# A change to a kernel

A Trainium2 kernel in Tile. Each change is traced through the code before it is run; then its result is given, and at the end why.

## The inputs

From the reference program:

~~~python
D_MODEL = 1024
BATCH = 1
SEQ = 256
DEPTH = 2
N_A_LAYERS = DEPTH // 2
N_B_LAYERS = DEPTH - N_A_LAYERS
MEM_TOKENS = 256
D_FF = 2816
HEAD_DIM = 64
MEM_HEADS = 4
MEM_WIDTH = MEM_HEADS * HEAD_DIM
MLSTM_HEADS = 4
MLSTM_HEAD_DIM = 192
MLSTM_WIDTH = MLSTM_HEADS * MLSTM_HEAD_DIM
MLSTM_CHUNK = 128
CONV_WIDTH = 4
DILATED_GROUPS = ((128, 1), (512, 4), (2048, 16))
HEADS_PER_GROUP = 4
N_DIL_HEADS = HEADS_PER_GROUP * len(DILATED_GROUPS)
DIL_WIDTH = N_DIL_HEADS * HEAD_DIM
A_IN_WIDTH = 4 * MLSTM_WIDTH + 2 * MLSTM_HEADS + MEM_WIDTH
B_IN_WIDTH = DIL_WIDTH + MEM_WIDTH
NUM_BUCKETS = 32
MAX_DISTANCE = 2048
RMS_EPS = 1e-6
NEG_INF = -1e30
ATTN_SCALE = HEAD_DIM ** -0.5
kernel_name = 'yoco_mlstm_dilated_macaron_hybrid'
_drawn_inputs = setup_inputs
def setup_inputs(seed: int = 0) -> dict:
    key = jax.random.key(seed)
    ks = iter(jax.random.split(key, 40))
    nrm = lambda shape, scale: jax.random.normal(next(ks), shape, jnp.float32) * scale
    gain = lambda shape: 1.0 + nrm(shape, 0.02)
    D, F = D_MODEL, D_FF
    return {
        'x': nrm((BATCH, SEQ, D), 1.0),
        'mem': nrm((BATCH, MEM_TOKENS, D), 1.0),
        'ffn1_norm': gain((DEPTH, D)),
        'ffn1_w_gate': nrm((DEPTH, D, F), D ** -0.5),
        'ffn1_w_up': nrm((DEPTH, D, F), D ** -0.5),
        'ffn1_w_down': nrm((DEPTH, F, D), F ** -0.5),
        'ffn2_norm': gain((DEPTH, D)),
        'ffn2_w_gate': nrm((DEPTH, D, F), D ** -0.5),
        'ffn2_w_up': nrm((DEPTH, D, F), D ** -0.5),
        'ffn2_w_down': nrm((DEPTH, F, D), F ** -0.5),
        'mix_norm': gain((DEPTH, D)),
        'mem_norm': gain((DEPTH, D)),
        'w_mem_kv': nrm((DEPTH, D, 2 * MEM_WIDTH), D ** -0.5),
        'mem_q_norm': gain((DEPTH, HEAD_DIM)),
        'mem_k_norm': gain((DEPTH, HEAD_DIM)),
        'a_w_in': nrm((N_A_LAYERS, D, A_IN_WIDTH), D ** -0.5),
        'a_conv': nrm((N_A_LAYERS, CONV_WIDTH, 2 * MLSTM_WIDTH), CONV_WIDTH ** -0.5),
        'a_gate_bias': jnp.concatenate([nrm((N_A_LAYERS, MLSTM_HEADS), 0.1),
                                        3.0 + nrm((N_A_LAYERS, MLSTM_HEADS), 0.5)], axis=-1),
        'a_h_norm': gain((N_A_LAYERS, MLSTM_HEADS, MLSTM_HEAD_DIM)),
        'a_w_out': nrm((N_A_LAYERS, MLSTM_WIDTH + MEM_WIDTH, D), (MLSTM_WIDTH + MEM_WIDTH) ** -0.5),
        'b_w_q': nrm((N_B_LAYERS, D, B_IN_WIDTH), D ** -0.5),
        'b_q_norm': gain((N_B_LAYERS, HEAD_DIM)),
        'b_w_out': nrm((N_B_LAYERS, DIL_WIDTH + MEM_WIDTH, D), (DIL_WIDTH + MEM_WIDTH) ** -0.5),
        'kv_norm': gain((D,)),
        'w_kv': nrm((D, 2 * DIL_WIDTH), D ** -0.5),
        'kv_k_norm': gain((HEAD_DIM,)),
        'rel_bias': nrm((NUM_BUCKETS, N_DIL_HEADS), 0.3),
    }
def setup_inputs(seed=0):
    import zlib
    import numpy as np
    out = dict(_drawn_inputs(seed))
    spreads = {}
    factors = {'ffn1_norm': 4.447,
     'ffn2_norm': 5.416,
     'mix_norm': 3.933,
     'mem_norm': 8.0,
     'mem_q_norm': 8.0,
     'mem_k_norm': 8.0,
     'a_h_norm': 6.461,
     'b_q_norm': 8.0,
     'kv_norm': 8.0,
     'kv_k_norm': 8.0,
     'rel_bias': 2.822}
    for name, (base, spread) in spreads.items():
        noise = np.random.default_rng([zlib.crc32(name.encode()), seed]).standard_normal(out[name].shape)
        drawn = base * np.exp(spread * noise) if base else spread * noise
        out[name] = __import__('jax').numpy.asarray(drawn.astype(out[name].dtype))
    for name, factor in factors.items():
        out[name] = (out[name] * factor).astype(out[name].dtype)
    return out
~~~

## The kernel

This version passes the check below. Parts that the changes do not touch are left out, as marked.

~~~python
from contextlib import ExitStack
import numpy as np
import concourse.bass as bass
import concourse.tile as tile
from concourse import mybir
F32 = mybir.dt.float32
F32R = mybir.dt.float32r
BF16 = mybir.dt.bfloat16
AF = mybir.ActivationFunctionType
ALU = mybir.AluOpType
AX = mybir.AxisListType
PSUM = bass.MemoryType.PSUM
DRAM = bass.MemoryType.DRAM
P = 128
D = 1024
NK = D // P
FF = 2816
FB = 256
NB = FF // FB
EPS = 1e-6
NEG = -1e30
DK = 192
MW = 768
GROUPS = ((128, 1), (512, 4), (2048, 16))
RING = 8
RAW = 6
AHEAD = 3
SLACK = 0.8
LATER = 1.5
EARLY = 0.0
FIRST = 4
TAIL = 3
START = 0.0
A_ORDER = (6, 7, 0, 1, 2, 3, 4, 5)
B_ORDER = (0, 2, 4, 6, 7, 1, 3, 5)
def kper(layer, which, b):
    return 1 if (layer, which, b) == (0, 1, 0) else 2
def _stream():
    units = []
    def proj(key, name, index, cols, each):
        k = 0
        while k < NK:
            n = min(each, NK - k)
            width = n * sum(b - a for _, a, b in cols)
            units.append((key + (k,), (name, index, cols, k, n), width))
            k += n
    def rows(key, name, index, order):
        for c in order:
            units.append((key + (c,), (name, index, None, c, 1), D))
    def ffn(layer, which):
        g, u, d = (f"ffn{which}_w_{s}" for s in ("gate", "up", "down"))
        def gu(b):
            lo, hi = b * FB, (b + 1) * FB
            proj(("gu", layer, which, b), None, layer, ((g, lo, hi), (u, lo, hi)), kper(layer, which, b))
        def dn(b):
            for c in range(2):
                units.append((("dn", layer, which, b, c), (d, layer, None, 2 * b + c, 1), D))
        gu(0)
        for b in range(1, NB - 1):
            gu(b)
            if b < NB - 2:
                dn(b - 1)
        gu(NB - 1)
        for b in range(NB - 3, NB):
            dn(b)
    def single(key, name, index, lo, hi, kper):
        proj(key, None, index, ((name, lo, hi),), kper)
    def memory(layer):
        units.append((("memT", layer, 0), None, 0))
        units.append((("memT", layer, 1), None, 0))
        single(("mkv", layer), "w_mem_kv", layer, 0, 512, 2)
    ffn(0, 1)
    single(("a", "gq"), "a_gq", None, 0, 264, 3)
    for key, lo in (("q0", 0), ("k0", MW), ("v0", 2 * MW), ("mem", None),
                    ("q1", 384), ("k1", MW + 384), ("v1", 2 * MW + 384),
                    ("o0", 3 * MW), ("o1", 3 * MW + 384)):
        if lo is None:
            memory(0)
        else:
            single(("a", key), "a_w_in", 0, lo, lo + 384, 2)
    rows(("ao",), "a_w_out", 0, A_ORDER)
    ffn(0, 2)
    for b in range(3):
        single(("kv", b), "w_kv", None, b * 512, (b + 1) * 512, 2)
    memory(1)
    ffn(1, 1)
    for b in range(2):
        single(("bq", b), "b_w_q", 0, b * 512, (b + 1) * 512, 2)
    rows(("bo",), "b_w_out", 0, B_ORDER)
    ffn(1, 2)
    return units
def _pack(units, w):
    parts = []
    for _, src, _ in units:
        if src is None:
            continue
        name, index, cols, k, n = src
        if cols is None:
            a = w[name][index] if index is not None else w[name]
            parts.append(a[k * P:(k + 1) * P, :].reshape(-1))
            continue
        pieces = []
        for cname, lo, hi in cols:
            a = w[cname][index] if index is not None else w[cname]
            pieces.append(a[k * P:(k + n) * P, lo:hi].reshape(n, P, hi - lo))
        parts.append(np.concatenate(pieces, axis=2).transpose(1, 0, 2).reshape(-1))
    return np.concatenate(parts)
def _bucket(dist):
    max_exact = 16
    d_f = np.maximum(dist, 1).astype(np.float32)
    large = max_exact + (np.log(d_f / np.float32(max_exact)) / np.float32(np.log(2048 / max_exact))
                         * np.float32(16)).astype(np.int32)
    large = np.minimum(large, 31)
    return np.where(dist < max_exact, dist, large)
# ... lines 115 to 129 left out
def _rev(ap):
    a = [list(e) for e in ap.ap]
    step, n = a[-1]
    a[-1] = [-step, n]
    return bass.AP(ap.tensor, ap.offset + (n - 1) * step, a)
class _Model:
    COST = {"scalar": (0.03, 0.9e-3), "vector": (0.07, 1.04e-3), "gpsimd": (0.24, 0.8e-3)}
    SAME = {"scalar": 0.1, "vector": 0.12, "gpsimd": 0.1, "tensor": 0.0, "sync": 0.0}
    CROSS = {("tensor", "scalar"): 0.2, ("tensor", "vector"): 0.2, ("scalar", "vector"): 0.13,
# ... lines 139 to 141 left out
    TABLES = {AF.Silu: "silu", AF.Exp: "exp", AF.Ln: "ln", AF.Sigmoid: "sigmoid"}
    def __init__(self):
        self.clock = {"scalar": 0.6, "vector": 0.6, "gpsimd": 0.6, "tensor": 0.6, "sync": 1.6}
        self.marks = {}
        self.slots = {}
        self.banks = set()
        self.table = None
        self.latest = 0.0
        self.window, self.columns, self.fast = 0, 0.0, False
    @staticmethod
    def span(ap):
        a = ap.ap
        lo = ap.offset % a[0][0] if a[0][0] else ap.offset
        hi = lo + 1
        for step, n in a[1:]:
            if step < 0:
                lo += step * (n - 1)
            else:
                hi += step * (n - 1)
        return ap.tensor.name, lo, hi
    def ready(self, ap, write=False, engine=None):
        name, lo, hi = self.span(ap)
        base, marks = self.marks.get(name, (0.0, ()))
        return max([base] + [t + self.lag(e, engine, w) for l, h, t, w, e in marks
                             if l < hi and lo < h and (w or write)
                             or name in self.banks and e != engine and not (w or write)])
    def lag(self, before, engine, written=True):
        if before == engine:
            return self.SAME[engine] if written else 0.0
        return self.CROSS.get((before, engine), 0.25)
    def mark(self, ap, t, write, engine):
        name, lo, hi = self.span(ap)
        if name not in self.marks:
            return
        base, marks = self.marks[name]
        marks = [m for m in marks if not (lo <= m[0] and m[1] <= hi and m[2] <= t and write >= m[3])]
        self.marks[name] = (base, marks + [(lo, hi, t, write, engine)])
    def tile(self, key, bufs, t, bank=False):
        held = self.slots.setdefault(key, [])
        base = 0.0
        if len(held) >= bufs:
            old = held.pop(0)
            b, marks = self.marks.pop(old, (0.0, ()))
            base = max([b] + [m[2] + 0.2 for m in marks])
        held.append(t.tensor.name)
        if bank:
            self.banks.add(t.tensor.name)
        self.marks[t.tensor.name] = (base, [])
    def free(self, key, bufs):
        held = self.slots.get(key, [])
        if len(held) < bufs:
            return 0.0
        b, marks = self.marks.get(held[0], (0.0, ()))
        return max([b] + [m[2] + 0.2 for m in marks])
    def product(self, columns, cycles, rows, outs, ins):
        window = 10.24 / 3
        at = max([self.ready(a, False, "tensor") for a in ins] +
                 [self.ready(a, True, "tensor") for a in outs] + [self.clock["tensor"]])
        i = int(at / window)
        if i != self.window:
            self.fast = i == self.window + 1 and self.columns >= 3060
            self.window, self.columns = i, 0.0
        self.columns += columns * rows / P
        self.run("tensor", cycles / (2400 if self.fast else 1200) + 0.0027, outs, ins)
    def run(self, engine, cost, outs, ins, delay=0.0):
        at = max([self.ready(a, False, engine) for a in ins] +
                 [self.ready(a, True, engine) for a in outs] + [0.0])
        start = max(self.clock[engine], at)
        end = start + cost
        self.clock[engine] = end
        end += delay
        for a in ins:
            self.mark(a, end, False, engine)
        for a in outs:
            self.mark(a, end, True, engine)
        self.latest = max(self.latest, end)
class _Engine:
    def __init__(self, model, name, engine):
        self.model, self.name, self.engine = model, name, engine
    def __getattr__(self, method):
        call, model, name = getattr(self.engine, method), self.model, self.name
# ... lines 223 to 250 left out
class _Pool:
    def __init__(self, model, pool, bufs, bank):
        self.model, self.pool, self.bufs, self.bank = model, pool, bufs, bank
    def tile(self, shape, dtype, tag=None, bufs=None, name=None):
        kw = {k: v for k, v in (("tag", tag), ("bufs", bufs)) if v is not None}
        t = self.pool.tile(shape, dtype, name=name, **kw)
        self.model.tile((id(self), tag or name), bufs or self.bufs, t[:], self.bank)
        return t
class _Engines:
    def __init__(self, model, nc):
        for name in ("scalar", "vector", "gpsimd", "sync"):
            setattr(self, name, _Engine(model, name, getattr(nc, name)))
FREE = "free"
class _Chain:
    def __init__(self, steps, ready):
        self.steps, self.ready = steps, ready
        self.done, self.busy, self.free = False, False, False
class _Kernel:
    def __init__(self, tc, ctx, io, out, units):
        self.model = _Model()
        self.tc, self.nc, self.io, self.out = tc, _Engines(self.model, tc.nc), io, out
        self.pe = tc.nc.tensor
        self.units = units
        self.index = {u[0]: i for i, u in enumerate(units)}
        self.offset = []
        off = 0
        for _, src, width in units:
            self.offset.append(off)
            off += P * width
        self.tiles = {}
# ... lines 281 to 285 left out
        self.raw = {}
# ... lines 287 to 290 left out
        def pool(name, bufs=1, **kw):
            return self.pool(ctx, name, bufs, **kw)
# ... lines 293 to 296 left out
        self.work = pool("work", 2)
# ... lines 298 to 300 left out
        self.acc = pool("acc", 4, space=PSUM)
        self.dram = pool("dram", space=DRAM)
        self.banks = {"tp": self.tp, "acc": self.acc}
        self.held = {"tp": 0, "acc": 0}
    def pool(self, ctx, name, bufs=1, **kw):
        p = ctx.enter_context(self.tc.tile_pool(name=name, bufs=bufs, **kw))
        return _Pool(self.model, p, bufs, kw.get("space") == PSUM)
    @property
    def now(self):
        return self.model.clock["tensor"]
    def spawn(self, steps):
        c = _Chain(steps, self.now)
        self.side.append(c)
        return c
    def step(self, c):
        model = self.model
        outer, model.latest = model.latest, 0.0
        c.busy = True
        self.nested += 1
        try:
            delay = next(c.steps)
            if delay == FREE:
                c.free, delay = True, 0.0
            c.ready = max(model.latest, c.ready) + (delay or 0.0)
        except StopIteration:
            c.done = c.free = True
            self.side.remove(c)
        c.busy = False
        self.nested -= 1
        model.latest = max(outer, model.latest)
    def earliest(self):
        return min((c for c in self.side if not c.busy), key=lambda c: c.ready, default=None)
    def until(self, t):
        while True:
            c = self.earliest()
            w = self.unit_ready()
            if min(w, c.ready if c else 1e9) > max(t, self.now):
                return
            if c is None or w < c.ready:
                self.emit_unit()
            else:
                self.step(c)
    def tick(self):
        self.until(0.0)
    def finish(self, *chains):
        for c in chains:
            while c is not None and not c.done:
                e = self.earliest() if not self.nested else c
                self.step(c if c.ready <= e.ready else e)
    def wait(self, *chains):
        for c in chains:
            while not c.done:
                self.model.latest = max(self.model.latest, c.ready + 0.01)
                yield
    def when(self, *aps):
        self.model.latest = max([self.model.latest] + [self.model.ready(a) for a in aps])
        yield
    def psum(self, pool, shape, name):
        p, waited = self.banks[pool], 0.0
        while True:
            if self.held[pool] >= p.bufs:
                yield 0.05
                continue
            t = self.model.free((id(p), pool), p.bufs) - EARLY
            if t <= max(self.now, waited):
                break
            waited = t
            self.model.latest = max(self.model.latest, t)
            yield
        self.held[pool] += 1
        return p.tile(shape, F32, tag=pool, name=name)
    def leave(self, pool):
        self.held[pool] -= 1
    def load_unit(self):
        i, self.loaded = self.loaded, self.loaded + 1
        _, src, width = self.units[i]
        if src is None:
            return
        raw = self.rawp.tile([P, 1024], F32, tag="raw", name=f"raw{i}")
        o = self.offset[i]
        self.nc.sync.dma_start(raw[:, :width],
                               self.io["wts"][o:o + P * width].rearrange("(p w) -> p w", p=P))
        self.raw[i] = raw
    def emit_unit(self):
        i, self.next = self.next, self.next + 1
        key, src, width = self.units[i]
        hi = self.ring.tile([P, 1024], F32R, tag="hi", name=f"hi{i}")
        lo = self.ring.tile([P, 1024], F32R, tag="lo", name=f"lo{i}")
        def steps(raw):
            self.nc.scalar.copy(hi[:, :width], raw[:, :width])
            yield
            self.nc.vector.tensor_tensor(lo[:, :width], raw[:, :width],
                                         hi.bitcast(F32)[:, :width], ALU.subtract)
            self.running.remove(c)
            self.loads()
        if src is None:
            c = self.spawn(self.memory_unit(key[2], hi, lo))
        else:
            while self.loaded <= i:
                self.room()
                self.load_unit()
            c = self.spawn(steps(self.raw.pop(i)))
            self.running.append(c)
            self.step(c)
        self.tiles[i] = (hi, lo, c)
    def loads(self):
        while self.loaded < len(self.units) and len(self.raw) + len(self.running) < RAW:
            self.load_unit()
    def room(self):
        while len(self.raw) + len(self.running) >= RAW:
            self.finish(self.running[0])
    def unit_ready(self):
        i = self.next
        if i >= min(len(self.units), self.freed + RING):
            return 1e9
        if self.units[i][1] is None:
            return 0.0
        self.loads()
        if i not in self.raw:
            return 1e9
        model = self.model
        at = max(model.ready(self.raw[i][:, :self.units[i][2]]),
                 model.free((id(self.ring), "hi"), RING), model.free((id(self.ring), "lo"), RING))
        if i - self.freed < AHEAD:
            return at
        return max(at, model.clock["scalar"] - SLACK, model.clock["vector"] - SLACK)
    def get(self, *key):
        i = self.index[key]
        while self.next <= i:
            assert self.next < self.freed + RING, key
            self.emit_unit()
        hi, lo, chain = self.tiles[i]
        self.finish(chain)
        return hi, lo
    def release(self, *key):
        i = self.index[key]
        self.used[i] += 1
        while self.freed < len(self.units) and \
                self.used[self.freed] == (2 if self.units[self.freed][1] else 1):
            self.tiles.pop(self.freed)
            self.freed += 1
    def matmul(self, out, lhsT, rhs, start, stop):
        self.pe.matmul(out, lhsT=lhsT, rhs=rhs, start=start, stop=stop)
        n = out.free_size()
        columns = n if lhsT.dtype == F32R else 4 * n
        self.model.product(columns, max(columns, 4 * lhsT.free_size()) if columns > n else n,
                           lhsT.partition_size(), [out], [lhsT, rhs])
    def transpose(self, out, in_, ident):
        self.pe.transpose(out, in_, ident)
        self.model.product(2 * P, 2 * P, P, [out], [in_])
    def mm3(self, ps, x, w, start, stop):
        (xh, xl), (wh, wl) = x, w
        self.matmul(ps, xh, wl, start, False)
        self.matmul(ps, xh, wh, False, False)
        self.matmul(ps, xl, wh, False, stop)
        self.tick()
    def split(self, hi, lo, src):
        self.nc.scalar.copy(hi, src)
        yield
        self.nc.vector.tensor_tensor(lo, src, hi.bitcast(F32), ALU.subtract)
    def rpow(self, ss, n, scale):
        nc = self.nc
        e = self.small.tile([P, 16], F32, tag="rpe", name="rp_e")
        r = self.small.tile([P, 16], F32, tag="rpr", name="rp_r")
        nc.gpsimd.tensor_scalar(e[:, :n], ss, scale, EPS, ALU.mult, ALU.add)
        nc.gpsimd.tensor_tensor(r[:, :n], e[:, :n], self.mhalf[:, :n], ALU.pow)
        return r
    def rms(self, src, out, later=LATER):
        nc = self.nc
        yield from self.when(src)
        yield later
        ss = self.small.tile([P, 2], F32, tag="ss", name="ss")
        for h in range(2):
            junk = self.work.tile([P, 512], BF16, tag="junk", name="junk")
            nc.scalar.activation(junk, src[:, h * 512:(h + 1) * 512], AF.Square, scale=1.0 / 32.0,
                                 accum_out=ss[:, h:h + 1])
        yield
        nc.gpsimd.tensor_scalar(out, ss[:, 0:1], ss[:, 1:2], EPS, ALU.add, ALU.add)
        nc.gpsimd.tensor_tensor(out, out, self.mhalf[:, 0:1], ALU.pow)
    def transposed(self, src, hi, lo, chunks, gain=None):
        nc = self.nc
        ps = yield from self.psum("tp", [P, 4, P], "tps")
# ... lines 483 to 499 left out
    def xt_tiles(self, t):
        hi = self.keep.tile([P, NK, P], F32R, tag=f"xh{t}", name=f"xh{t}")
        lo = self.keep.tile([P, NK, P], F32R, tag=f"xl{t}", name=f"xl{t}")
        return hi, lo
    def norm(self, t, h, gain, later):
        if h == 0:
            self.xT[t] = self.xt_tiles(t)
        else:
            yield from self.wait(self.normed[t][0])
        yield from self.when(self.x[t][:, h * 512:(h + 1) * 512])
        if later:
            yield later
        yield from self.transposed(self.x[t], *self.xT[t], [4 * h + j for j in range(4)], gain)
    def then(self, gain, old=False, later=0.0):
        def after(t, h):
            self.normed[t] = self.normed[t][:1] if h else []
            self.normed[t].append(self.spawn(self.norm(t, h, self.gains[gain], t * later)))
            if h and not old:
                self.rstd[t] = self.keep.tile([P, 1], F32, tag=f"rstd{t}", bufs=2, name="rstd")
                self.stats[t] = self.spawn(self.rms(self.x[t], self.rstd[t], LATER + later))
        return after
    def head_norm(self, src, n, out, rstd):
        nc = self.nc
        sq = self.work.tile([P, 512], F32, tag="sq", name="sq")
        nc.scalar.activation(sq[:, :n * 64], src, AF.Square, scale=rstd)
        yield
        ss = self.small.tile([P, 8], F32, tag="hss", name="hss")
# ... lines 527 to 535 left out
    def query_rms(self, src, n, q, out, rstd):
        nc = self.nc
        sq = self.work.tile([P, 512], F32, tag="sq", name="sq")
        nc.scalar.activation(sq[:, :n * 64], src, AF.Square, scale=rstd)
        nc.vector.tensor_scalar(q, src, rstd, None, ALU.mult)
        yield FREE
        ss = self.small.tile([P, 8], F32, tag="hss", name="hss")
        nc.vector.tensor_reduce(ss[:, :n], sq[:, :n * 64].rearrange("p (h e) -> p h e", e=64),
                                AX.X, ALU.add)
        nc.gpsimd.tensor_scalar(ss[:, :n], ss[:, :n], 64 * EPS, None, ALU.add)
        nc.gpsimd.tensor_tensor(out, ss[:, :n], self.mhalf[:, :n], ALU.pow)
    def memory_load(self, layer):
        self.mem_gain = self.gains[7 + layer]
        self.mem_tiles = []
        for m in range(2):
            mt = self.work.tile([P, D], F32, tag="mem", name="mt")
            self.nc.sync.dma_start(mt, self.io["mem"][0, m * P:(m + 1) * P, :])
            self.mem_tiles.append(mt)
            if layer == 0:
                self.mem_stats[m] = self.spawn(self.rms(mt, self.mem_rstd[m]))
    def memory_unit(self, m, hi, lo):
        mt = self.mem_tiles[m]
        yield from self.when(mt)
        h3, l3 = (a.rearrange("p (k t) -> p k t", k=NK) for a in (hi, lo))
        for h in range(2):
            yield from self.transposed(mt, h3, l3, [4 * h + j for j in range(4)], self.mem_gain)
            if h == 0:
                yield
    def project(self, ps, x, key, n, kper):
        for k in range(0, NK, kper):
            if isinstance(x, int):
                self.finish(*self.normed[x][:1 if k + kper <= 4 else 2])
            hi, lo = self.xT[x] if isinstance(x, int) else x
            wh, wl = self.get(*key, k)
            self.until(max(self.model.ready(a) for a in (wl, lo[:, k:min(k + kper, NK), :])))
            for j in range(min(kper, NK - k)):
                s = slice(j * n, (j + 1) * n)
                self.mm3(ps, (hi[:, k + j, :], lo[:, k + j, :]), (wh[:, s], wl[:, s]),
                         k + j == 0, k + j == NK - 1)
            self.release(*key, k)
            self.tick()
    def block(self, x, key, n, kper, after):
        b = self.bank
        self.bank = 1 - b
        c = self.holder[b]
        while c is not None and not c.free:
            e = self.earliest()
            self.step(c if c.ready <= e.ready else e)
        ps = self.mm.tile([P, 512], F32, tag="mm", name=str(key[0]) + "ps")
        self.project(ps[:, :n], x, key, n, kper)
        self.holder[b] = self.spawn(after(ps))
        self.tick()
        return self.holder[b]
    def ffn(self, layer, which, after):
        nc = self.nc
        acc = [[self.acc.tile([P, 512], F32, tag="acc", name=f"acc{t}{h}") for h in range(2)]
               for t in range(2)]
        chains, hT = {}, {}
        def hidden(b, t):
            def steps(ps):
                yield from self.wait(self.stats[t])
                rstd = self.rstd[t]
                sil = self.work.tile([P, FB], F32, tag="ta", bufs=4, name="sil")
                nc.scalar.activation(sil, ps[:, :FB], AF.Silu, scale=rstd)
                yield
                h = self.work.tile([P, FB], F32, tag="ta", bufs=4, name="h")
                nc.vector.scalar_tensor_tensor(h, ps[:, FB:], rstd, sil, ALU.mult, ALU.mult)
                yield FREE
                tp = yield from self.psum("tp", [P, 512], "tph")
                for c in range(2):
                    self.transpose(tp[:, c * P:(c + 1) * P], h[:, c * P:(c + 1) * P], self.ident)
                yield
                hh = self.work.tile([P, FB], F32R, tag="hh", bufs=5, name="hh")
                hl = self.work.tile([P, FB], F32R, tag="hl", bufs=5, name="hl")
                yield from self.split(hh, hl, tp[:, :FB])
                self.leave("tp")
                hT[b, t] = (hh, hl)
            return steps
        def gu(b, t):
            chains[b, t] = self.block(t, ("gu", layer, which, b), 512, kper(layer, which, b), hidden(b, t))
        def dn(b, t):
            self.finish(chains.pop((b, t)))
            hh, hl = hT.pop((b, t))
            last = b == NB - 1
            pairs = [(c, h) for h in range(2) for c in range(2)] if last else \
                    [(c, h) for c in range(2) for h in range(2)]
            for n, (c, h) in enumerate(pairs):
                wh, wl = self.get("dn", layer, which, b, c)
                self.until(max(self.model.ready(a) for a in (wl, hl)))
                s = slice(c * P, (c + 1) * P)
                f = slice(h * 512, (h + 1) * 512)
                self.mm3(acc[t][h], (hh[:, s], hl[:, s]), (wh[:, f], wl[:, f]),
                         b == 0 and c == 0, last and c == 1)
                if last and n % 2:
                    nc.vector.scalar_tensor_tensor(self.x[t][:, f], acc[t][h], 0.5, self.x[t][:, f],
                                                   ALU.mult, ALU.add)
                    after(t, h)
                if h == 1:
                    self.release("dn", layer, which, b, c)
                self.tick()
        for b in range(NB - 1):
            for t in range(2):
                gu(b, t)
            if 0 < b < NB - 2:
                for t in range(2):
                    dn(b - 1, t)
        gu(NB - 1, 0)
        dn(NB - 3, 0)
        gu(NB - 1, 1)
        dn(NB - 2, 0)
        dn(NB - 1, 0)
        for b in range(NB - 3, NB):
            dn(b, 1)
    def memory_kv(self, layer, pool):
        nc = self.nc
        kmT = pool.tile([P, 2, 256], F32, tag="kmT", name="kmT")
        vm = pool.tile([P, 2, 256], F32, tag="vm", name="vm")
        mk = self.mk[layer]
        chains = []
        def keys(m):
            def steps(ps):
                kn = self.work.tile([P, 512], F32, tag="kn", name="kn")
                yield from self.wait(self.mem_stats[m])
                rstd = self.mem_rstd[m]
                nc.scalar.activation(vm[:, m, :], ps[:, 256:], AF.Copy, scale=rstd)
                yield from self.head_norm(ps[:, :256], 4, kn[:, :256], rstd)
                tp = yield from self.psum("tp", [P, 4, P], "tpk")
                for c in range(2):
                    self.transpose(tp[:, c, :], kn[:, c * P:(c + 1) * P], self.ident)
                yield
                nc.scalar.activation(kmT[:, :, m * P:(m + 1) * P], tp[:, :2, :], AF.Copy, scale=mk)
                self.leave("tp")
# ... lines 668 to 674 left out
    def memory_attn(self, qT, rq, mem, dst):
        nc = self.nc
        kmT, vm, chains = mem
        yield from self.wait(*chains)
        yield from self.when(kmT, vm, *qT)
        rq = rq.rearrange("p (c j) -> p j c", j=2)
        turned = []
        for j in range(2):
# ... lines 683 to 687 left out
            nm = self.small.tile([P, 2], F32, tag="nm", name="nm")
# ... lines 689 to 691 left out
            both = self.work.tile([P, 2, 512], F32, tag="mem", name="mp")
            p = both[:, 0, :].rearrange("p (c m) -> p c m", c=2)
            pT = both[:, 1, :].rearrange("p (b t) -> p b t", b=4)
            den = self.small.tile([P, 2], F32, tag="den", name="den")
# ... lines 696 to 721 left out
        self.leave("acc")
    def out_part(self, key, t, acc, haT, order, chunks, after=None):
        nc = self.nc
        last = chunks[-1] == order[-1]
# ... lines 726 to 742 left out
    def mixer_a(self, after):
        nc, io = self.nc, self.io
        with ExitStack() as ctx:
            mp = self.pool(ctx, "ma")
            convw = mp.tile([P, 12, 4], F32, name="convw")
            nc.sync.dma_start(convw, io["conv"])
            gbias = mp.tile([P, 8], F32, name="gbias")
            gb = io["a_gate_bias"][0]
            nc.sync.dma_start(gbias, bass.AP(gb.tensor, gb.offset, [[0, P], [1, 8]]))
            hgain = mp.tile([P, MW], F32, name="hgain")
# ... lines 753 to 755 left out
            vx = mp.tile([P, 2, 4, DK + 1], F32, name="vx")
            nc.gpsimd.memset(vx[:, :, :, DK:DK + 1], 1.0)
            qT = [mp.tile([P, 3, 256], F32, name=f"qT{i}") for i in range(2)]
            kT = [mp.tile([P, 3, 256], F32, name=f"kT{i}") for i in range(2)]
            qmT = [mp.tile([P, 2, P], F32, name=f"qmT{t}") for t in range(2)]
            rq = [mp.tile([P, 4], F32, name=f"rqa{t}") for t in range(2)]
            haM = [[mp.tile([P, 2, P], F32R, name=f"ham{t}{i}") for i in range(2)]
                   for t in range(2)]
            g = mp.tile([P, 2, 8], F32, name="g")
            ab = mp.tile([P, 2, 4], F32, name="ab")
            nlf = mp.tile([P, 2, 4], F32, name="nlf")
            uT = mp.tile([4, 256], F32, name="uT")
            ncg = mp.tile([4, 256], F32, name="ncg")
            uc = mp.tile([P, 2, 8], F32, name="uc")
            em = mp.tile([P, 2, 4], F32, name="em")
            ha = [mp.tile([P, MW], F32, name=f"ha{t}") for t in range(2)]
            def query(t):
                def steps(ps):
                    yield from self.wait(self.stats[t])
                    rstd = self.rstd[t]
                    nc.vector.scalar_tensor_tensor(g[:, t, :], ps[:, 256:264], rstd, gbias,
                                                   ALU.mult, ALU.add)
                    qn = self.work.tile([P, 512], F32, tag="kn", name="qn")
                    yield from self.query_rms(ps[:, :256], 4, qn[:, :256], rq[t], rstd)
                    yield
                    tp = yield from self.psum("tp", [P, 4, P], "tpq")
                    for c in range(2):
                        self.transpose(tp[:, c, :], qn[:, c * P:(c + 1) * P], self.ident)
                    yield
                    nc.scalar.activation(qmT[t], tp[:, :2, :], AF.Copy, scale=mq)
                    self.leave("tp")
# ... lines 787 to 819 left out
            def conv(pre, base, dst):
                yield from self.when(*pre)
                y = mp.tile([P, 3, 256], F32, tag="y", bufs=2, name="y")
# ... lines 823 to 837 left out
            def qk(name, base, dst, between=lambda t: None):
                pre = []
                def copy(t):
                    def steps(ps):
                        pr = self.work.tile([P, 384], F32, tag="ta", bufs=4, name="pre")
                        nc.scalar.activation(pr, ps[:, :384], AF.Copy, scale=self.rstd[t])
                        pre.append(pr)
                        yield
                    return steps
# ... lines 847 to 851 left out
            def vproj(pair):
                def copy(t):
                    def steps(ps):
                        nc.scalar.activation(vx[:, t, 2 * pair:2 * pair + 2, 0:DK],
                                             ps[:, :384].rearrange("p (h e) -> p h e", h=2),
                                             AF.Copy, scale=self.rstd[t])
                        yield
                    return steps
                for t in range(2):
                    c = self.block(t, ("a", f"v{pair}"), 384, 2, copy(t))
                self.finish(c)
            def head(h, wait):
# ... lines 864 to 867 left out
                e = self.work.tile([P, 384], F32, tag="hh", bufs=5, name="e")
# ... lines 869 to 879 left out
                yield
                yield from self.wait(*wait)
                yield from self.when(kT[pair], qT[pair], e)
                ps = yield from self.psum("acc", [P, 512], "sc")
# ... lines 884 to 890 left out
                w = self.work.tile([P, 384], F32, tag="hl", bufs=5, name="w")
# ... lines 892 to 901 left out
                den = self.small.tile([P, 2], F32, tag="dn", name="dn")
                nd = self.small.tile([P, 2], F32, tag="dn2", name="nd")
# ... lines 904 to 907 left out
                hm = self.work.tile([P, 2, DK], F32, tag="hh", bufs=5, name="hm")
# ... lines 909 to 912 left out
                ss = self.small.tile([P, 2], F32, tag="ss", name="ssh")
                for t in range(2):
                    junk = self.work.tile([P, 512], BF16, tag="junk", name="junk")
# ... lines 916 to 920 left out
                for t in range(2):
                    nc.vector.scalar_tensor_tensor(ha[t][:, f], hm[:, t, :], r[:, t:t + 1],
                                                   hgain[:, f], ALU.mult, ALU.mult)
            def heads(pair, wait):
                return [self.spawn(head(2 * pair + j, wait)) for j in range(2)]
            def oproj(pair, t, wait):
                def gated(t):
                    def steps(ps):
                        sg = self.work.tile([P, 384], F32, tag="ta", bufs=4, name="sg")
                        nc.scalar.activation(sg, ps[:, :384], AF.Sigmoid, scale=self.rstd[t])
                        yield from self.wait(*wait)
                        f = slice(pair * 384, (pair + 1) * 384)
                        nc.vector.tensor_tensor(ha[t][:, f], ha[t][:, f], sg, ALU.mult)
                        yield
                    return steps
                return self.block(t, ("a", f"o{pair}"), 384, 2, gated(t))
            def turned(t, parts):
                for chunks, waits in parts:
                    yield from self.wait(*waits)
                    yield from self.when(*[ha[t][:, c * P:(c + 1) * P] for c in chunks])
                    yield from self.transposed(ha[t], *haTt[t], chunks)
                    yield
            query_chains = []
            def first_block(t):
                query_chains.append(self.block(t, ("a", "gq"), 264, 3, query(t)))
                if t == 1:
                    self.memory_load(0)
                    query_chains.append(self.spawn(gates()))
            waits = [qk("q0", 0, qT[0], first_block), qk("k0", 6, kT[0])]
            vproj(0)
            self.finish(*query_chains)
            chains = heads(0, waits)
            mem = self.memory_kv(0, mp)
            def remember(t):
                yield from self.wait(*memory_chains[:t])
                yield from self.memory_attn([qmT[t][:, c, :] for c in range(2)], rq[t], mem,
                                            lambda: haM[t])
# ... lines 958 to 975 left out
            acc = [[self.acc.tile([P, 512], F32, tag="acc", name=f"oacc{t}{h}") for h in range(2)]
# ... lines 977 to 983 left out
    def shared_kv(self, again):
        nc, io = self.nc, self.io
        kp = self.shared
        self.kT = kp.tile([P, 6, 256], F32, name="kTs")
        self.v = kp.tile([P, 2, MW], F32, name="vs")
        self.bias = kp.tile([P, 12, 256], F32, name="bias")
        rel = kp.tile([32, 12], F32, name="rel")
        kg = self.kg
        def biases():
            nc.sync.dma_start(rel, io["rel_bias"])
            hot = self.work.tile([32, 384], F32, tag="ta", bufs=4, name="hot")
            nc.sync.dma_start(hot, io["consts"][0:32, 896:1280])
            mask = self.work.tile([12, 384], F32, tag="ta", bufs=4, name="mask")
# ... lines 997 to 1000 left out
            rr = self.work.tile([12, 384], F32, tag="ta", bufs=4, name="rr")
            nc.vector.tensor_tensor(rr, pb[0:12, :384], mask, ALU.add)
            self.leave("tp")
            diag = self.dram.tile([12, 384], F32, name="diag")
# ... lines 1005 to 1007 left out
        def taken(b, t):
            nk = (8, 4, 0)[b]
            def steps(ps):
                yield from self.wait(self.stats[t])
                rstd = self.rstd[t]
                if nk < 8:
                    v0 = (0, 0, 256)[b]
                    nc.scalar.activation(self.v[:, t, v0:v0 + 512 - nk * 64], ps[:, nk * 64:],
                                         AF.Copy, scale=rstd)
                if nk:
                    kn = self.work.tile([P, 512], F32, tag="kn", name="kn")
                    yield from self.head_norm(ps[:, :nk * 64], nk, kn[:, :nk * 64], rstd)
                    tp = yield from self.psum("tp", [P, 4, P], "tpk")
                    for c in range(nk // 2):
                        self.transpose(tp[:, c, :], kn[:, c * P:(c + 1) * P], self.ident)
                    nc.scalar.activation(self.kT[:, 4 * b:4 * b + nk // 2, t * P:(t + 1) * P],
                                         tp[:, :nk // 2, :], AF.Copy, scale=kg)
                    self.leave("tp")
# ... lines 1026 to 1036 left out
    def mixer_b(self, after):
        nc, io = self.nc, self.io
        with ExitStack() as ctx:
            mp = self.pool(ctx, "mb")
            qg, mq = self.qg, self.mq[1]
            qT = [mp.tile([P, NK, P], F32, name=f"qTb{t}") for t in range(2)]
            rq = [mp.tile([P, 16], F32, name=f"rqb{t}") for t in range(2)]
            haT = [None, None]
            def query(b, t):
                def steps(ps):
                    qn = self.work.tile([P, 512], F32, tag="kn", name="qn")
                    yield from self.wait(self.stats[t])
                    rstd = self.rstd[t]
                    yield from self.query_rms(ps, 8, qn, rq[t][:, 8 * b:8 * b + 8], rstd)
                    yield
                    tp = yield from self.psum("tp", [P, 4, P], "tpq")
                    for c in range(4):
                        self.transpose(tp[:, c, :], qn[:, c * P:(c + 1) * P], self.ident)
                    if b == 0:
                        nc.scalar.activation(qT[t][:, 0:4, :], tp, AF.Copy, scale=qg)
                    else:
                        nc.scalar.activation(qT[t][:, 4:6, :], tp[:, 0:2, :], AF.Copy, scale=qg)
                        nc.scalar.activation(qT[t][:, 6:8, :], tp[:, 2:4, :], AF.Copy, scale=mq)
                    self.leave("tp")
                return steps
            def attend(t, j, queries, before, pT):
                yield from self.wait(*queries, *before)
                yield from self.when(qT[t], rq[t])
                ns = t + 1
                n = ns * P
                if t == 0:
                    s = self.work.tile([P, 3, P], F32, tag="ta", bufs=4, name="s")
                    pa = yield from self.psum("acc", [P, 4, P], "pa")
                    ps = [pa[:, g, :] for g in range(3)]
                else:
                    s = mp.tile([P, 3, 256], F32, tag="s", bufs=2, name="s")
# ... lines 1073 to 1088 left out
                nm = self.small.tile([P, 1], F32, tag="nmb", name="nmb")
                nc.vector.tensor_reduce(nm, s, AX.XY, ALU.max, negate=True)
                yield
                den = self.small.tile([P, 1], F32, tag="denb", name="denb")
# ... lines 1093 to 1098 left out
                for lo in range(0, len(blocks), 3):
# ... lines 1100 to 1103 left out
                    pt = self.work.tile([P, 3, P], F32, tag=("hh", "hl")[j % 2], bufs=5, name="pTb")
                    nc.scalar.copy(pt, tp[:, :3, :])
                    self.leave("tp")
                    pT += [pt[:, q, :] for q in range(3)]
            def values(t, p, lanes, pT, before):
                yield from self.wait(*lanes, *before)
                yield from self.when(pT[0][-1], pT[1][-1])
                ns = t + 1
# ... lines 1112 to 1121 left out
                self.leave("acc")
            def remember(t, queries, before):
                yield from self.wait(*queries, *before)
                yield from self.memory_attn([qT[t][:, 6 + c, :] for c in range(2)],
                                            rq[t][:, 12:16], self.mem1,
                                            lambda: [a[:, 6:8, :] for a in haT[t]])
            lanes, pairs, memory = [[], []], [[], []], [None, None]
            def attention(t):
                queries = [self.block(t, ("bq", b), 512, 2, query(b, t)) for b in range(2)]
                haT[t] = self.xt_tiles(t)
                for p in range(2):
                    pT = [[], []]
                    for j in range(2):
                        before = [lanes[t - 1][2 * p + j]] if t else []
                        before += lanes[t][j:j + 1] if t and p else []
                        before += pairs[0][p:p + 1] if t else []
                        lanes[t].append(self.spawn(attend(t, 2 * p + j, queries, before, pT[j])))
                    pairs[t].append(self.spawn(values(t, p, lanes[t][2 * p:], pT, [])))
                memory[t] = self.spawn(remember(t, queries, memory[:t]))
            def out(t, pool, tag):
                chunks = [tuple(a[:, c, :] for a in haT[t]) for c in range(NK)]
                acc = [pool.tile([P, 512], F32, tag=tag, name=f"oacc{t}{h}") for h in range(2)]
                self.finish(pairs[t][0])
                self.out_part("bo", t, acc, chunks, B_ORDER, B_ORDER[:3])
                self.finish(memory[t])
                self.out_part("bo", t, acc, chunks, B_ORDER, B_ORDER[3:5])
                self.finish(pairs[t][1])
                self.out_part("bo", t, acc, chunks, B_ORDER, B_ORDER[5:], after)
# ... lines 1150 to 1154 left out
    def run(self, stop=None):
        nc, io = self.nc, self.io
        self.x, self.xT = [], [None, None]
        self.rstd, self.stats, self.normed = [None, None], [None, None], [[], []]
        self.mem_rstd = [self.keep.tile([P, 1], F32, name=f"memr{m}") for m in range(2)]
        self.mem_stats = [None, None]
        self.mhalf = self.const.tile([P, 16], F32, name="mhalf")
        nc.gpsimd.memset(self.mhalf, -0.5)
        table = self.const.tile([P, 1], F32, name="table")
        nc.scalar.activation(table, self.mhalf[:, 0:1], AF.Silu)
        def load_x(t, h):
            if h == 0:
                self.x.append(self.keep.tile([P, D], F32, name=f"x{t}"))
            f = slice(h * 512, (h + 1) * 512)
            nc.sync.dma_start(self.x[t][:, f], io["x"][0, t * P:(t + 1) * P, f])
        load_x(0, 0)
        c = self.const.tile([P, 384], F32, name="consts")
        nc.sync.dma_start(c[:, 0:P], io["consts"][:, 0:P])
        self.ident, self.tri, self.ones = (c[:, i * P:(i + 1) * P] for i in range(3))
        g = self.const.tile([P, 78], F32, name="gains")
# ... lines 1175 to 1188 left out
        def store(t, h):
            f = slice(h * 512, (h + 1) * 512)
            nc.sync.dma_start(self.out[0, t * P:(t + 1) * P, f], self.x[t][:, f])
# ... lines 1192 to 1194 left out
        self.sel = self.const.tile([4, 512], F32, name="sel")
# ... lines 1196 to 1215 left out
_PLAIN = ["x", "mem", "a_gate_bias", "a_h_norm", "rel_bias"]
def _arrays(inputs):
    w = {k: np.asarray(v) for k, v in inputs.items()}
    units = _stream()
# ... lines 1220 to 1233 left out
    return units, arrays
def _program(tc, units, io, out, stop=None):
    with ExitStack() as ctx:
        ctx.enter_context(tc.manual_schedule())
        _Kernel(tc, ctx, io, out, units).run(stop)
def kernel(**inputs):
    import concourse.bacc as bacc
    from concourse.bass_utils import run_bass_kernel_spmd
    units, arrays = _arrays(inputs)
    nc = bacc.Bacc("TRN2", target_bir_lowering=False, num_devices=1)
    io = {k: nc.dram_tensor(f"in_{k}", a.shape, mybir.dt.from_np(a.dtype), kind="ExternalInput").ap()
          for k, a in arrays.items()}
    out = nc.dram_tensor("out_0", (1, 256, D), F32, kind="ExternalOutput").ap()
    with tile.TileContext(nc, ) as tc:
        _program(tc, units, io, out)
    r = run_bass_kernel_spmd(nc, [{f"in_{k}": a for k, a in arrays.items()}], core_ids=[0])
    return r.results[0]["out_0"]
~~~

## The check

Each version is built for the chip and then run in the instruction-level simulator with its race detector on. The run must end, and the outputs must be finite and agree with the reference within bounds. A version can fail by a data race, a semaphore race, a deadlock, NaN or inf, wrong values, a read of memory that it has not written, or a refusal by the build. The simulator fills memory that was never written with NaN and refuses most reads of bytes that still belong to an earlier tile. Tile gives a tile its slot at its first write; tiles of one tag take their slots in the order in which the code first writes them, while other ready work may be reordered; a deadlock over slots is found when the kernel is built.

## Change 1, to the kernel above

~~~diff
--- before.py
+++ after.py
@@ -399,10 +399,10 @@
             while self.loaded <= i:
                 self.room()
                 self.load_unit()
-            c = self.spawn(steps(self.raw.pop(i)))
+            self._r = self.raw.pop(i); c = self.spawn(steps(self._r))
             self.running.append(c)
             self.step(c)
-        self.tiles[i] = (hi, lo, c)
+        self.tiles[i] = (self._r.bitcast(F32R) if src is not None else hi, lo, c)
     def loads(self):
         while self.loaded < len(self.units) and len(self.raw) + len(self.running) < RAW:
             self.load_unit()
~~~

### Trace

1. The diff, hunk by hunk.
   - `self._r = self.raw.pop(i); c = self.spawn(steps(self._r))`: the raw tile of unit i (tag "raw", `[P, 1024]` F32) is also kept on the object.
   - `self.tiles[i] = (self._r.bitcast(F32R) if src is not None else hi, lo, c)`: for every streamed weight unit, the first operand that `get` hands to the matmuls is the raw tile viewed as F32R. `lo` and the memory units stay as they were. No tag, shape, bank or explicit semaphore changes.

2. Is `_r` the right tile when `self.tiles[i]` is set? Between the two lines only `self.running.append(c)` and `self.step(c)` run. The first step issues `nc.scalar.copy(hi..., raw...)` and yields, so no nested `emit_unit` replaces `_r`. For `src is None` the conditional takes `hi`, so an unset `_r` is never read. The name is sound.

3. Shape of the view: F32 and F32R are both 4 bytes, and `hi.bitcast(F32)[:, :width]` already slices a bitcast tile. `wh[:, s]` in `project` and `wh[:, f]` in `dn` therefore cover the same columns. The DMA writes `raw[:, :width]` before these reads, so nothing unwritten is read.

4. Values: `lo = raw - hi`, and the products become `xh*lo + xh*raw + xl*raw`. If the array reads raw rounded exactly as the scalar copy rounds, the sum is unchanged; otherwise the correction is partly counted twice, at the size of the rounding. The Trainium skill does not say how the array treats unrounded bits under F32R, nor whether the build insists on a producer that rounds. This place stays open and is secondary.

5. Lifetime of raw. Before the change, its last readers were the scalar copy and the vector subtract. After the subtract, `self.running.remove(c)` and `self.loads()` let a new raw be loaded; the cap is `len(self.raw) + len(self.running) < RAW` with RAW = 6. That count treats the slot as free once the subtract is issued. Now the matmuls are readers too, and they come later. Question: can the next raw in the slot be demanded before those matmuls?

6. First trips. `kper(0, 1, 0)` returns 1, so `ffn(0, 1)` begins with `("gu", 0, 1, 0, k)` for k = 0..7: eight units, indices 0..7, each 512 wide. `gu(0, 0)` calls `block`, whose `project` walks k = 0..7 for t = 0. Each `release` adds one to `used[i]`, and a unit is freed only at 2. Only afterwards does `gu(0, 1)` walk the same eight units for t = 1. The ring has RING = 8 hi/lo pairs, just enough: `self.next < self.freed + RING` reads 7 < 0 + 8 for the last unit.

7. Slots for that block. The line creating `rawp` is left out, but `load_unit` passes no `bufs`, and the load cap of six matches a pool of RAW = 6 slots. Raws 0..5 fill them. After unit 0's subtract is issued, `loads` asks for raw6, which shares raw0's slot. Raw0's readers now include the t = 0, k = 0 matmuls and the t = 1, k = 0 matmuls. A slot is given up when all accessors of its tile are done.

8. The chain: the DMA into raw6 waits for raw0's release; that waits for `mm3` of t = 1, k = 0. On TensorE, that product comes after t = 0, k = 6 and k = 7, and the skill's TensorE page states that MATMULs start and complete in program order. The t = 0, k = 6 product reads raw6 directly and `lo6` computed from it, so it waits for the DMA. The circle is closed.

9. Can any schedule break it? The t = 0, k = 6 product cannot drop its data, and `manual_schedule` keeps the written TensorE order, with t = 0 ahead of t = 1. The bookkeeping in `_Model` only picks issue order and does not shorten raw0's life. Eight simultaneously live raws cannot fit in six slots.

10. Other blocks: with kper 2 there are four units per gu block, which alone would fit in six. The eight `ao` and `bo` rows, and prefetch up to eight units ahead, stress the same pool, but the first block fails earlier.

11. Weighing: the circle of steps 6 to 8 arises in the first feed-forward block on every schedule, provided the pool has fewer than eight slots, as RAW indicates. The rounding question of step 4 would matter only if the slots did not deadlock first. The forecast is a slot deadlock, found when the kernel is built.

Verdict before the run: it deadlocks (chance of passing: 5 in 100).

### Result

The version deadlocked.

~~~text
DeadlockException: Deadlock detected!
Tile raw6_145 (needed by I-146, InstDMACopy from kernel.py::224) is waiting for a slot of tag 'raw' of pool 'raw' (bufs=6); all of that tag's slots are held by raw0_98, raw1_101, raw2_103, raw3_105, raw4_107, raw5_114.
If the tiles on a line above must be live at the same time, raise bufs= for their tag or give some of them another tag.
  line 1247, in kernel: with tile.TileContext(nc, ) as tc:
~~~

## Why change 1 failed

Another version passed the same check. Against the failing version (the hunks that bear on the fault; 5 others are left out):

~~~diff
--- before.py
+++ after.py
@@ -399,10 +404,10 @@
             while self.loaded <= i:
                 self.room()
                 self.load_unit()
-            self._r = self.raw.pop(i); c = self.spawn(steps(self._r))
+            c = self.spawn(steps(self.raw.pop(i)))
             self.running.append(c)
             self.step(c)
-        self.tiles[i] = (self._r.bitcast(F32R) if src is not None else hi, lo, c)
+        self.tiles[i] = (hi, lo, c)
     def loads(self):
         while self.loaded < len(self.units) and len(self.raw) + len(self.running) < RAW:
             self.load_unit()
~~~

`self.tiles[i] = (self._r.bitcast(F32R) if src is not None else hi, lo, c)` makes the matmuls readers of the raw tile. Before it, the scalar copy and the vector subtract were the readers, and the load count still assumes that: `self.running.remove(c)` and `self.loads()` run once the subtract is issued, and the next `load_unit` takes a slot of tag "raw".

The first block has eight units, because `kper` returns 1 for `(0, 1, 0)`. `project` walks k = 0..7 for t = 0 before `gu(0, 1)` reads the same tiles for t = 1. So raw0 to raw5 each keep a t = 1 reader that TensorE, in the written order, reaches only after the t = 0 products on raw6 and raw7. Those need the load of raw6, which needs one of the six slots. The message shows this point: raw6_145 waits and raw0 to raw5 hold all of `bufs=6`.

The rule, from the message and the code: a slot returns only when every accessor of its tile is done. The printed hunk restores `c = self.spawn(steps(self.raw.pop(i)))` and `self.tiles[i] = (hi, lo, c)`, so matmuls read `hi` from the ring of eight and raw ends with the subtract. That cures the cycle.

On a chip. The build stops while the instructions are being ordered, so no program exists and nothing reaches a chip.

The trace in hindsight. The forecast was right. Steps 5 to 8 decided it: the matmuls extend raw's life, and the t = 0, k = 6 product needs raw6 while the t = 1 product still holds raw0. Step 7 inferred the pool size from RAW because the line creating `rawp` is left out; the message confirms `bufs=6`. Step 4's doubt, whether the array reads unrounded F32R bits as the scalar copy rounds them and whether the build accepts them, is not settled, since the build stopped first. The passing version does not have that doubt: its first operand is again `hi`, written as F32R by the scalar copy. Step 10's remark on the `ao` and `bo` rows was not run.

To carry over. When a change lets later instructions read a staging tile directly, recount that tag's simultaneously live tiles up to the new last reader against its `bufs`, taking the block that holds the most tiles across two passes.
